# A change to a kernel

A Trainium2 kernel in raw Bass. Each change is traced through the code before it is run; then its result is given, and at the end why.

## The inputs

From the reference program:

~~~python
D_MODEL = 1024
BATCH = 1
SEQ = 128
DEPTH = 1
DEC_BATCH = 1
DEC_SEQ = 128
PAST_LEN = 128
GRID_W = 64
EPS = 1e-6
SSM_WIDTH = D_MODEL // 2
SSM_GROUP = 16
SSM_GROUPS = SSM_WIDTH // SSM_GROUP
SSM_STATE = 64
MLA_HEADS = 8
QK_NOPE = 64
QK_ROPE = 32
V_DIM = 64
Q_RANK = 384
KV_RANK = 256
MLA_WIDTH = MLA_HEADS * V_DIM
MIX_WIDTH = SSM_WIDTH + MLA_WIDTH
IN_WIDTH = SSM_WIDTH + Q_RANK + KV_RANK + QK_ROPE
IN_SPLITS = (SSM_WIDTH, SSM_WIDTH + Q_RANK, SSM_WIDTH + Q_RANK + KV_RANK)
ROPE_BASE = 10000.0
Q_BLOCK = 128
N_KEYS = 128
N_EXPERTS = N_KEYS * N_KEYS
PEER_HEADS = 8
PEER_TOPK = 16
KEY_DIM = 128
TOKEN_BLOCK = 128
kernel_name = "hymba_s5_mla_peer_prefix_dit"
F32 = jnp.float32
~~~

The reference program's inputs, by name, type and shape:

~~~text
x_prompt: float32 [1, 128, 1024]
x_sample: float32 [1, 128, 1024]
c: float32 [1, 1024]
cache_ckv: float32 [1, 1, 128, 256]
cache_krope: float32 [1, 1, 128, 32]
state_ssm: float32 [1, 1, 2, 2, 32, 64]
c_ctx: float32 [1024]
w_mod: float32 [1, 1024, 6144]
b_mod: float32 [1, 6144]
norm1: float32 [1, 1024]
w_in: float32 [1, 1024, 1184]
ssm_lam_re: float32 [1, 2, 32, 64]
ssm_lam_im: float32 [1, 2, 32, 64]
ssm_log_dt: float32 [1, 2, 32]
ssm_b_re: float32 [1, 2, 32, 64, 16]
ssm_b_im: float32 [1, 2, 32, 64, 16]
ssm_c_re: float32 [1, 2, 32, 16, 64]
ssm_c_im: float32 [1, 2, 32, 16, 64]
ssm_d: float32 [1, 512]
w_glu: float32 [1, 512, 512]
q_norm: float32 [1, 384]
w_uq: float32 [1, 384, 768]
kv_norm: float32 [1, 256]
w_uk: float32 [1, 256, 512]
w_uv: float32 [1, 256, 512]
w_out: float32 [1, 1024, 1024]
norm2: float32 [1, 1024]
w_query: float32 [1, 1024, 2048]
sub_keys: float32 [1, 8, 2, 128, 128]
u_table: float32 [1, 16384, 1024]
v_table: float32 [1, 16384, 1024]
final_norm: float32 [1024]
~~~

## The kernel

This version passes the check below. Parts that the changes do not touch are left out, as marked.

~~~python
import math
from contextlib import ExitStack
import numpy as np
import concourse.bass as bass
from concourse import mybir
F32 = mybir.dt.float32
U32 = mybir.dt.uint32
ALU = mybir.AluOpType
ACT = mybir.ActivationFunctionType
AX = mybir.AxisListType
P = 128
G = 2
D = 1024
KD = D // P
# ... lines 15 to 25 left out
QKV = QR + ROPE + KVR
HEADS = 8
QK = NOPE + ROPE
SCALE = QK ** -0.5
PH, TOPK, NKEYS = 8, 16, 128
HI = PH * 2
PICKS = PH * TOPK
BATCH = 4
# ... lines 34 to 39 stand in the diff
MAGIC = 12582912.0
INV_2PI = 1.0 / (2.0 * math.pi)
C1 = 6.28125
# ... lines 43 to 49 stand in the diff
PAGES += [("mod2a.0", 15), ("out1.1", 14), ("out0.0", 2), ("mod2a.1", 8), ("out1.0", 13), ("mod2a.2", 9), ("mod2a.3", 15), ("query0.0", 8), ("query0.1", 9)]
PAGES += [(f"mod2b.{i}", (15, 3)[i % 2]) for i in range(4)]
PAGES += [("query1.0", LATE2), ("query1.1", LATE), ("query2.0", 1), ("query2.1", 14), ("query3.0", 8), ("query3.1", 9)]
# ... lines 53 to 64 stand in the diff
    for pick in range(PICKS * G):
        if pick in arriving:
            queue.insert(0, (arriving[pick], None))
        page_, prior = queue.pop(0)
        rows.append(page_)
        before.append(prior)
        count[page_] = count.get(page_, 0) + 1
        uses.append(count[page_])
        if pick - 2 in ADDED:
            queue.append((rows[pick - 2], pick - 2))
        if pick not in ADDED and (page_ != 15 or pick >= 45):
            queue.append((page_, pick))
    return rows, before, uses
ADDED = [2, 5, 9, 13] + list(range(41, 96, 4))
def summed_rank(pick):
    return pick + 1 - added_rank(pick)
def added_rank(pick):
    return sum(p <= pick for p in ADDED)
# ... lines 83 to 109 left out
def layer(nc, x_prompt, x_sample, consts_in, powers_in, w_mod01, w_mod2, b_mod, w_in_u, w_in_qkv, bmat, cmat,
          w_glu, w_uq, kv_norm, w_ukv, w_out, w_query, keys, uv_table,
          final_norm, cache_ckv, cache_krope,
          y_prompt, y_sample, new_ckv, new_krope, new_ssm):
    plan = bank_plan()
    ROW, ROW_BEFORE, ROW_USE = row_plan()
    with ExitStack() as ctx:
        def sb(name, shape, dt=F32):
            return ctx.enter_context(nc.sbuf_tensor(name, shape, dt))
        def sem(name):
            return ctx.enter_context(nc.semaphore(name))
        WIN0 = 8 * PAGE
        Y0 = WIN0 + 128 + 4096
        Z0 = Y0 + 2 * DT * 6 * SP_
        TAB0 = Z0 + 2 * 4 * 8 * 2 * SL
        U0 = TAB0 + 2 * DT * SL
        MEM = U0 + 1024
        TOK1 = 15 * PAGE
# ... lines 128 to 133 stand in the diff
        mixT = hT
        modrow = sb("modrow", [P, 3, 512])
        brow = sb("brow", [P, 512])
        scol = sb("scol", [P, KD, 32])
        krope = sb("krope", [P, 3, ROPE])
        cqT1 = sb("cqT1", [P, QR])
        ones0 = sb("ones0", [P, 2 * SL])
# ... lines 141 to 147 stand in the diff
            cut[name] = consts[:, at:at + n]
            at += n
        ccol = cut["ccol"].rearrange("p (k g) -> p k g", k=KD)
        lam_sb, dcol, n1col, n2col, qncol, kvcol = (cut[k] for k in ("lam", "dcol", "n1col", "n2col", "qncol", "kvcol"))
        h0_sb = cut["h0"].rearrange("p (r a g) -> p r a g", r=2, g=G)
# ... lines 153 to 157 left out
        def part(n):
            o[0] += n
            return small[:, o[0] - n:o[0]]
        msx, rstd = part(2), part(2)
        ms_a, rstd_a = part(4), part(4)
        ms_2, rstd_2 = part(2), part(2)
        ms_f, rstd_f = part(2), part(2)
        rad4 = part(DT)
        hlast = part(2 * DT)
# ... lines 167 to 178 stand in the diff
            o[0] += n
            return mem[:, o[0] - n:o[0]]
        tops = part(64).rearrange("p (i n) -> p i n", i=4)
        topi = part(64).bitcast(U32).rearrange("p (i n) -> p i n", i=4)
        topf = part(64).rearrange("p (i n) -> p i n", i=4)
        best = part(UP).rearrange("p (a n) -> p a n", a=2)
        pos = part(UP).bitcast(U32).rearrange("p (a n) -> p a n", a=2)
# ... lines 186 to 191 stand in the diff
        o = [6 * PAGE]
        def early(n):
            o[0] += n
            return mem[:, o[0] - n:o[0]]
# ... lines 196 to 223 left out
        rt = mem[:, 11 * PAGE:11 * PAGE + 512].rearrange("p (i a d) -> p i a d", i=2, a=HEADS)
        far = mem[:, 6 * PAGE:8 * PAGE]
# ... lines 226 to 252 left out
        g2b = late[:, 2048:4096].rearrange("p (g n) -> p g n", g=G)
        fnb, out2 = late[:, 4096:5120], late[:, 5120:6144]
        keys_sb = page(10).rearrange("p (i n) -> p i n", i=HI)
        s_sb = [late[:, 4096 + 512 * u:4608 + 512 * u] for u in range(4)] + [yb[:, 1536:2048]]
        s_sb += [late[:, 512 * u:512 * u + 512] for u in range(UNITS - 5)]
# ... lines 258 to 261 left out
        diag = page(12)[:, 0:DEEP * P].rearrange("p (k n) -> p k n", k=DEEP)
        root_diag = [diag[:, DEEP - 1, :], cqT1[:, 0:P]]
        def row_of(pick):
            return page(ROW[pick])
        filled = [sem(f"bank{b}_filled") for b in range(8)]
        emptied = [sem(f"bank{b}_emptied") for b in range(8)]
        landed = {p: sem(f"page{p}_landed") for p in (0, 1, 2, 3, 4, 5, 6, 7, 8, 9, 13, 14, 15, LATE, LATE2)}
        uq_tail_in = sem("uq_tail_in")
        mod_used = sem("mod_used")
        consts_here, powers_in_, x_in, b_in, c_in, brow_in, late_in = (
            sem(n) for n in ("consts_here", "powers_here", "x_in", "b_in", "c_in", "brow_in", "late_in"))
        kvb_in, keys_in, fn_in, cache_in = (sem(n) for n in ("kvb_in", "keys_in", "fn_in", "cache_in"))
        act_step, dve_step, pool_step, pool_set = sem("act_step"), sem("dve_step"), sem("pool_step"), sem("pool_set")
        silu_ready, dt_ready, lrp_ready, mag_ready, arg_ready, sine_ready, coef_used = (
            sem(n) for n in ("silu_ready", "dt_ready", "lrp_ready", "mag_ready", "arg_ready", "sine_ready", "coef_used"))
        angle_ready, tab_ready, xpow_ready, x0_ready, lag0_ready, ypow_ready = (
            sem(n) for n in ("angle_ready", "tab_ready", "xpow_ready", "x0_ready", "lag0_ready", "ypow_ready"))
        sqx_ready, rstdx_ready, xn_ready = sem("sqx_ready"), sem("rstdx_ready"), sem("xn_ready")
        cols_ready = sem("cols_ready")
        sqa_ready, rstda_ready, latent_ready, ckv_ready, krope_ready = (
            sem(n) for n in ("sqa_ready", "rstda_ready", "latent_ready", "ckv_ready", "krope_ready"))
        rad4_ready, dec_ready, bu_ready, bu_used, prod_ready, v_ready, g_ready, qd_ready, qp_ready, last_ready = (
            sem(n) for n in ("rad4_ready", "dec_ready", "bu_ready", "bu_used", "prod_ready", "v_ready", "g_ready",
                             "qd_ready", "qp_ready", "last_ready"))
        sum_ready, out_used, cols2_ready, rootd_ready = (sem(n) for n in ("sum_ready", "out_used", "cols2_ready", "rootd_ready"))
        qkv_used, first_ready = sem("qkv_used"), sem("first_ready")
        ut_in, toep_in = ([sem(f"{n}_in{c}") for c in range(NC)] for n in ("ut", "toep"))
        y_ready, ysb_ready, ysh_ready, y_read, yg_ready, ygh_ready, ssm_ready = (
            sem(n) for n in ("y_ready", "ysb_ready", "ysh_ready", "y_read", "yg_ready", "ygh_ready", "ssm_ready"))
        q_ready, k_ready, nb_ready, exp_ready, rr_ready, probs_ready = (
            sem(n) for n in ("q_ready", "k_ready", "nb_ready", "exp_ready", "rr_ready", "probs_ready"))
        g1_ready, sq2_ready, rstd2_ready, h2_ready, g2_ready = (
            sem(n) for n in ("g1_ready", "sq2_ready", "rstd2_ready", "h2_ready", "g2_ready"))
        scores_ready, best_ready, gexp_ready, idx_ready, gates_ready = (
            sem(n) for n in ("scores_ready", "best_ready", "gexp_ready", "idx_ready", "gates_ready"))
        row_landed = {p: sem(f"row{p}_landed") for p in sorted(set(ROW))}
        dots_ready, gel_ready, wts_ready, diag_ready, row_free, row_added = (
# ... lines 299 to 306 stand in the diff
            return psum[:, plan[name][0], :]
        def wait_filled(eng, name):
            b, n = plan[name]
            eng.wait_ge(filled[b], n)
# ... lines 311 to 327 left out
        SRC |= {f"mod2{s}.{i}": w_mod2["ab".index(s), i] for s in "ab" for i in range(4)}
        SRC |= {f"in_u.{i}": w_in_u[:, PAGE * i:PAGE * i + PAGE] for i in range(2)}
        SRC |= {f"qkv.{i}": w_in_qkv[:, 3 * QKV * i:min(3 * i + 3, KD) * QKV] for i in range(3)}
        SRC |= {"uq": w_uq[:, 0:1920], "ukv": w_ukv, "glu": w_glu}
        SRC |= {f"out{n}.{i}": w_out[n][:, PAGE * i:PAGE * i + PAGE] for n in range(2) for i in range(2)}
        SRC |= {f"query{n}.{i}": w_query[n][:, PAGE * i:PAGE * i + PAGE] for n in range(4) for i in range(2)}
# ... lines 334 to 337 left out
        def _(sp):
            def wait_used(name):
                if name in MOD:
                    sp.wait_ge(mod_used, MOD.index(name) + 1)
                else:
                    wait_filled(sp, LAST_USE[name])
            def load(name):
# ... lines 345 to 349 left out
                sp.dma_start(page(at_)[:, 0:src.shape[1]], src).then_inc(landed[at_], 16)
            def inputs_to_chunks(c):
                wait_emptied(sp, f"u_{c}")
                for j in range(4):
                    sp.dma_start(ut[:, c, j, :], us[32 * j:32 * j + 32, :, c, :]).then_inc(ut_in[c], 16)
            def kernel_windows(c):
                wait_emptied(sp, "K")
                for j in range(4):
                    rows = kern[32 * j:32 * j + 32, c, :]
                    windows = bass.AP(rows.tensor, rows.offset, [list(rows.ap[0]), [SP_, STEP], [1, STEP * SP_]])
                    sp.dma_start(toep[:, c, j, :], windows).then_inc(toep_in[c], 16)
            sp.dma_start(consts[:, :], consts_in).then_inc(consts_here, 16)
            sp.dma_start(powers.rearrange("p a k -> p (a k)"), powers_in).then_inc(powers_in_, 16)
            sp.dma_start(bm.rearrange("p r a q -> p (r a q)"), bmat).then_inc(b_in, 16)
            for k in range(2):
                load(f"mod0.{k}")
            sp.dma_start(x[:, 0, :], x_prompt).then_inc(x_in, 16)
            sp.dma_start(x[:, 1, :], x_sample).then_inc(x_in, 16)
            for k in range(2, 6):
                load(f"mod0.{k}")
            sp.wait_ge(pool_set, 1)
            sp.dma_start(brow[0:12, :], b_mod).then_inc(brow_in, 16)
            load("mod0.6")
            load("mod0.7")
            sp.dma_start(cm.rearrange("p r a q -> p (r a q)"), cmat).then_inc(c_in, 16)
            load("in_u.0")
            load("in_u.1")
            sp.dma_start(krope[:, 1, :], cache_krope).then_inc(late_in, 16)
            wait_filled(sp, "xT_0_1")
            sp.dma_start(kvb, kv_norm.to_broadcast([P, KVR])).then_inc(kvb_in, 16)
# ... lines 380 to 383 left out
            sp.wait_ge(coef_used, 1)
            load("uq")
            sp.dma_start(page(0)[:, 1344:1728], w_uq[:, 1920:2304]).then_inc(uq_tail_in, 16)
# ... lines 387 to 395 left out
            sp.wait_ge(last_ready, 2 * NC)
            load("mod2a.0")
            sp.wait_ge(y_ready, 2)
            load("out1.1")
            load("out0.0")
            sp.wait_ge(y_ready, NC)
            for n in range(ORDER["mod2a.1"], ORDER["mod2b.0"]):
                load(PAGES[n][0])
            sp.dma_start(page(10), keys).then_inc(keys_in, 16)
            wait_filled(sp, "at0")
            sp.dma_start(att[1].ckvn[:, 0, :], cache_ckv).then_inc(cache_in, 16)
# ... lines 407 to 410 left out
            sp.wait_ge(sq2_ready, 1)
            load("query1.1")
            load("mod2b.3")
            for n in range(ORDER["query2.0"], len(PAGES)):
                load(PAGES[n][0])
            sp.wait_ge(best_ready, 8)
# ... lines 417 to 425 stand in the diff
        def _(pe):
            def start(name):
                b, n = plan[name]
                if n > 1:
# ... lines 430 to 461 left out
            def pair_step(s, i):
                name, j0 = f"mq2{s}", 2 * "ab".index(s)
# ... lines 464 to 496 left out
            def input_weights(c):
                if c == 0:
                    pe.wait_ge(xpow_ready, 1)
                for r in range(2):
                    out = start(f"W_{c}_{r}")
                    for a in range(8):
                        for e in range(2):
                            es = slice(64 * e, 64 * e + 64)
# ... lines 505 to 529 left out
            def s5_in(u):
# ... lines 531 to 535 left out
                for r in range(2):
                    for a in range(8):
                        d, j = a // 4, a % 4
                        for e in range(2):
                            es = slice(64 * e, 64 * e + 64)
# ... lines 541 to 544 left out
            def y_local(u):
# ... lines 546 to 549 left out
                for j in range(4):
                    for e in range(2):
                        es = slice(64 * e, 64 * e + 64)
                        pe.matmul(out[es, 64 * j:64 * j + 64], toep[es, u, j, :], ut[es, u, j, :], start=j == 0, stop=False,
                                  tile_position=(64 * e, 64 * e))
            def y_carried(u):
                pe.wait_ge(sum_ready, 2 * u + 2)
                out = psum[:, 4 + u % 2, :]
                for j in range(4):
                    for d in range(2):
                        a = 4 * d + j
                        for r in range(2):
                            for e in range(2):
                                es = slice(64 * e, 64 * e + 64)
# ... lines 564 to 668 left out
            def out_projection(g, half, ks, first=False, last=False):
                name = f"mix_{g}_{half}"
                out = start(name) if first else bank(name)
                for i, k in enumerate(ks):
                    arrived(f"out{half}.{k // 4}")
                    mixed = ygh[:, 1, k, :] if g and k < 4 else mixT[:, k, P * g:P * g + P]
                    mm = pe.matmul(out, mixed, weight(f"out{half}.{k // 4}", 512, 4)[:, k % 4, :],
                                   start=first and i == 0, stop=last and i == len(ks) - 1)
                if last:
# ... lines 678 to 737 left out
                score_parts(f"sc_0_0{'ab'[half]}", 0, range(2 * half, 2 * half + 2))
            def accumulate(pick):
                g, first, last = pick // PICKS, pick % PICKS == 0, pick % PICKS == PICKS - 1
                if first:
# ... lines 742 to 749 stand in the diff
                        finish(mm, f"acc_{g}_{half}")
                if not last:
                    mm.then_inc(row_free, 1)
                elif g == 0:
# ... lines 754 to 832 left out
            out_projection(0, 0, range(4), last=True)
            columns_turned()
            out_projection(0, 1, range(4), last=True)
# ... lines 836 to 854 left out
            for pick in range(PICKS * G):
# ... lines 856 to 883 left out
                elif pick == 41:
                    out_projection(1, 0, range(6, 8), last=True)
                elif pick in (42, 43):
                    out_projection(1, 1, range(2 * pick - 80, 2 * pick - 78), last=pick == 43)
# ... lines 888 to 921 left out
                if pick not in ADDED:
                    accumulate(pick)
        @block.scalar
        def _(act):
# ... lines 926 to 1064 left out
            def first_query(half):
                name, two = f"qry_0_0{'ab'[half]}", slice(2 * half, 2 * half + 2)
                evacuate(qryT[:, two, :], bank(name).rearrange("p (i n) -> p i n", i=4)[:, two, :], name)
            def first_scored(half):
                name, two = f"sc_0_0{'ab'[half]}", slice(256 * half, 256 * half + 256)
                evacuate(s_sb[0][:, two], bank(name)[:, two], name)
                wait_emptied(act, name)
                act.sem_inc(scores_ready, 1)
            def soft_exp(found, lo, n_):
                act.wait_ge(best_ready, found)
# ... lines 1075 to 1082 stand in the diff
                    step(act.activation(inner, s_, ACT.Square, scale=math.sqrt(CUBE)))
                    step(act.activation(inner, inner, ACT.Identity, scale=s_, bias=s_))
                    step(act.activation(inner, inner, ACT.Tanh, scale=ROOT))
                    step(act.activation(half_dot, s_, ACT.Copy, scale=0.5))
                    act.activation(gel[:, cut_], inner, ACT.Identity, scale=half_dot, bias=half_dot).then_inc(gel_ready, 1)
                else:
# ... lines 1089 to 1096 stand in the diff
                act.wait_ge(wts_ready, pick + 1)
                if pick >= DEEP and pick - DEEP not in ADDED:
                    act.wait_ge(row_free, summed_rank(pick - DEEP))
                act.activation(diag[:, slot, :], ident, ACT.Copy, scale=wts[:, cut_]).then_inc(diag_ready, 1)
            act.wait_ge(consts_here, 16)
# ... lines 1102 to 1189 left out
            for pick in range(PICKS * G):
# ... lines 1191 to 1218 left out
                elif pick in BY_TANH:
                    two = 2 * BY_TANH.index(pick)
# ... lines 1221 to 1255 left out
                elif pick == 86:
                    scored(1, 3)
                elif pick in (104, 105, 106, 107):
                    spread_evac("g2", (pick - 104) // 2, pick % 2, g2b[:, (pick - 104) // 2, :], g2_ready)
# ... lines 1260 to 1272 stand in the diff
            def step(ins):
                n[0] += 1
                ins.then_inc(pool_step, 1)
                pool.wait_ge(pool_step, n[0])
# ... lines 1277 to 1282 left out
            step(pool.tensor_tensor(pair_sel.rearrange("p (j g) -> p j g", j=2), ident[:, 0:64].rearrange("p (j c) -> p j c", j=2)[:, :, 0:G],
                                    ident[:, 64:128].rearrange("p (j c) -> p j c", j=2)[:, :, 0:G], ALU.add))
# ... lines 1285 to 1287 left out
            def inverse_root(out, src, width, sem_, count, signal):
                pool.wait_ge(sem_, count)
                for lo, hi, w in width:
                    step(pool.tensor_scalar(src[:, lo:hi], src[:, lo:hi], 1.0 / w, EPS, ALU.mult, ALU.add))
                pool.tensor_tensor(out, src, half_neg[:, 0:src.shape[1]], ALU.pow).then_inc(signal, 1)
            inverse_root(rstd, msx, [(0, 2, D)], sqx_ready, 2, rstdx_ready)
# ... lines 1294 to 1300 left out
            for e in range(2):
                es = slice(64 * e, 64 * e + 64)
# ... lines 1303 to 1310 left out
            def s5_sums(u):
# ... lines 1312 to 1319 left out
                for r, op in ((0, ALU.add), (1, ALU.subtract)):
# ... lines 1321 to 1323 left out
            def s5_turns(u):
# ... lines 1325 to 1327 left out
                for r in range(2):
                    pool.wait_ge(qp_ready, 2 * u + 2)
                    pool.tensor_tensor(view(u, r), view(u, r), view(u, 2 + r), ALU.add).then_inc(sum_ready, 1)
            def s5_last(u):
                pool.wait_ge(sum_ready, 2 * u + 2)
                hl = hlast.rearrange("p (d r c j) -> p d r c j", d=2, r=2, c=NC)
# ... lines 1334 to 1339 stand in the diff
                    else:
                        wait_filled(pool, "at1")
                elif page_ == 3:
                    pool.wait_ge(mod_used, MOD.index("mod2b.3") + 1)
                elif page_ in (4, 5):
                    pool.wait_ge(qkv_used, page_ - 3)
                elif page_ in (2, 13):
                    pool.wait_ge(out_used, 1 + (2, 13).index(page_))
                elif page_ == 0:
                    wait_filled(pool, "q_1_1")
                elif page_ in (6, 7):
                    pool.wait_ge(sq2_ready, 2)
                elif page_ in (1, 14):
# ... lines 1353 to 1355 left out
            def gather(pick):
                if pick == 0:
                    pool.wait_ge(first_ready, 1)
                elif pick == 1 or pick % BATCH == 0:
                    pool.wait_ge(idx_ready, pick // BATCH + 1)
                if ROW_BEFORE[pick] is None:
                    available(ROW[pick], pick)
                elif ROW_BEFORE[pick] in ADDED:
# ... lines 1364 to 1369 stand in the diff
            for u in range(NC):
                if u + 1 < NC:
                    s5_sums(u + 1)
                if u == 1:
# ... lines 1374 to 1380 left out
            inverse_root(rstd_2[:, 0:1], ms_2[:, 0:1], [(0, 1, D)], sq2_ready, 1, rstd2_ready)
            for pick in range(PICKS * G):
                gather(pick)
                if pick == 4:
                    inverse_root(rstd_a[:, 2:4], ms_a[:, 2:4], [(0, 1, QR), (1, 2, KVR)], sqa_ready, 4, rstda_ready)
                if pick == 53:
# ... lines 1387 to 1397 stand in the diff
            step(pool.tensor_scalar(ms_f[:, 1:2], ms_f[:, 1:2], 1.0 / D, ms_low, ALU.mult, ALU.add))
            pool.tensor_tensor(rstd_f[:, 1:2], ms_f[:, 1:2], half_neg[:, 0:1], ALU.pow).then_inc(rstdf_ready, 1)
        @block.vector
        def _(dve):
# ... lines 1402 to 1406 left out
            def tt(out, a, b, op):
                step(dve.tensor_tensor(out, a, b, op))
# ... lines 1409 to 1412 left out
            tt(lr, lre, dtv, ALU.mult)
            dve.wait_ge(powers_in_, 16)
            dve.tensor_tensor(mag, powers, by_power(lr), ALU.mult).then_inc(lrp_ready, 1)
            tt(turns, lim, dtv, ALU.mult)
            step(dve.tensor_scalar(kturn, turns, INV_2PI, MAGIC, ALU.mult, ALU.add))
            step(dve.tensor_scalar(kturn, kturn, MAGIC, None, ALU.subtract))
            step(dve.scalar_tensor_tensor(turns, kturn, -C1, turns, ALU.mult, ALU.add))
            step(dve.scalar_tensor_tensor(turns, kturn, -C2, turns, ALU.mult, ALU.add))
            step(dve.tensor_scalar(turns, turns, INV_2PI, None, ALU.mult))
            def wrap(s, c, ready):
                step(dve.tensor_scalar(c, s, MAGIC, MAGIC, ALU.add, ALU.subtract))
                tt(s, s, c, ALU.subtract)
                dve.scalar_tensor_tensor(c, s, -1.0, s, ALU.mult, ALU.max).then_inc(ready, 1)
            tt(sang, powers, by_power(turns), ALU.mult)
            wrap(sang, cang, arg_ready)
            tt(t0, lre, lre, ALU.mult)
            tt(t1, lim, lim, ALU.mult)
            tt(t0, t0, t1, ALU.add)
# ... lines 1431 to 1433 left out
            tt(cang, cang, mag, ALU.mult)
            tt(sang, sang, mag, ALU.mult)
            step(dve.tensor_scalar(am1, cang[:, :, 8], -1.0, None, ALU.add))
            tt(t0, am1, lre, ALU.mult)
            tt(t1, sang[:, :, 8], lim, ALU.mult)
            tt(t0, t0, t1, ALU.add)
            tt(fre, t0, rden, ALU.mult)
            tt(t0, sang[:, :, 8], lre, ALU.mult)
            tt(t1, am1, lim, ALU.mult)
            tt(t0, t0, t1, ALU.subtract)
            tt(fim, t0, rden, ALU.mult)
# ... lines 1445 to 1447 left out
            tt(cre, ar4, wide(fre), ALU.mult)
            tt(ct, ai4, wide(fim), ALU.mult)
            tt(cre, cre, ct, ALU.subtract)
            tt(cim, ai4, wide(fre), ALU.mult)
            tt(ct, ar4, wide(fim), ALU.mult)
            tt(cim, cim, ct, ALU.add)
# ... lines 1454 to 1462 left out
            for r, op in ((0, ALU.subtract), (1, ALU.add)):
                tt(xrow[:, r], by_row(bm, r), steps_back(cre), ALU.mult)
                tt(sparer, by_row(bm, 1 - r), steps_back(cim), ALU.mult)
# ... lines 1466 to 1471 left out
            tt(tabs[:, 1, :, :], turns.unsqueeze(2).to_broadcast([P, DT, SL]), chunk_no.unsqueeze(1).to_broadcast([P, DT, SL]), ALU.mult)
            s_, c_ = tabs[:, 1, :, :], tabs[:, 0, :, :]
            step(dve.tensor_scalar(c_, s_, MAGIC, MAGIC, ALU.add, ALU.subtract))
            wait_filled(dve, "mcol")
            mc = bank("mcol").rearrange("p (q j c) -> p c q j", q=4, j=4)
            for half in range(2):
                ks = slice(4 * half, 4 * half + 4)
                step(dve.scalar_tensor_tensor(acol[:, :, ks], mc[:, 0:G, :, 2 + half], 1.0,
                                              n1col[:, ks].unsqueeze(1).to_broadcast([P, G, 4]), ALU.add, ALU.mult))
# ... lines 1481 to 1484 left out
            for g in range(G):
                for k in range(4):
                    ins = dve.tensor_scalar(hT[:, k, P * g:P * g + P], bank(f"xT_{g}_0")[:, P * k:P * k + P],
                                            acol[:, g, k:k + 1], bcol[:, g, k:k + 1], ALU.mult, ALU.add)
                    if k == 3:
                        empties(ins, f"xT_{g}_0")
            tt(s_, s_, c_, ALU.subtract)
# ... lines 1492 to 1495 left out
            tt(ya, mat(cm, 0), lag_re, ALU.mult)
            tt(spare, mat(cm, 1), lag_im, ALU.mult)
            dve.tensor_tensor(ya, ya, spare, ALU.subtract).then_inc(ypow_ready, 1)
            dve.wait_ge(ypow_ready, 1)
            tt(yb_, mat(cm, 1), lag_re, ALU.mult)
            tt(spare, mat(cm, 0), lag_im, ALU.mult)
# ... lines 1502 to 1513 left out
            def s5_scans(u):
# ... lines 1515 to 1518 left out
                for r in range(2):
                    dve.wait_ge(v_ready, 2 * u + r + 1)
                    dve.tensor_tensor_scan(work[u][:, 2 * r + 1, :], dec[:, u % 2, :, :].rearrange("p a n -> p (a n)"),
                                           work[u][:, 2 * r, :], 0.0, ALU.mult, ALU.add).then_inc(g_ready, 1)
# ... lines 1523 to 1529 left out
            def skip(c):
                dve.wait_ge(ysh_ready, c + 1)
                for g in range(G):
                    ins = dve.scalar_tensor_tensor(yT[:, c, g, :].rearrange("p (n s) -> p n s", s=STEP),
                                                   us[:, ::-1, c, CHUNKS * g:CHUNKS * g + CHUNKS].rearrange("p s n -> p n s"), dcol[:, c:c + 1],
                                                   psum[:, 4 + c % 2, 256 + P * g:256 + P * g + P].rearrange("p (n s) -> p n s", s=STEP),
                                                   ALU.mult, ALU.add)
                ins.then_inc(y_read, 1)
            def gated(g):
                dve.wait_ge(ygh_ready, 1)
                wait_emptied(dve, f"glu{g}")
                dve.scalar_tensor_tensor(ygh[:, 1, :, :] if g else mixT[:, 0:4, 0:P], th, 1.0, ygh[:, g, :, :],
                                         ALU.add, ALU.mult).then_inc(ssm_ready, 1)
            def softmax_max(g, q):
                a = att[g]
                some = slice(a.per * q, a.per * q + a.per)
# ... lines 1546 to 1556 left out
            def residual(g, half):
                name, cut_ = f"mix_{g}_{half}", slice(512 * half, 512 * half + 512)
                dve.wait_ge(g1_ready, 2 * g + 2)
                wait_filled(dve, name)
                empties(dve.tensor_tensor(tmpB[g][:, cut_], bank(name), g1b[g][:, cut_], ALU.mult), name)
                wait_emptied(dve, name)
                tt(x[:, g, cut_], x[:, g, cut_], tmpB[g][:, cut_], ALU.add)
            def norm_columns():
# ... lines 1565 to 1568 left out
                for half in range(2):
                    ks = slice(4 * half, 4 * half + 4)
                    step(dve.tensor_copy(bcol[:, :, ks], sc[:, 0:G, :, 2 + half]))
                    step(dve.scalar_tensor_tensor(acol[:, :, ks], sc[:, 0:G, :, half], 1.0, bcol[:, :, ks], ALU.add, ALU.add))
                    tt(acol[:, :, ks], acol[:, :, ks], n2col[:, ks].unsqueeze(1).to_broadcast([P, G, 4]), ALU.mult)
# ... lines 1574 to 1577 left out
            def normed_first():
                wait_filled(dve, "h2T_0_0")
                for k in range(4):
                    ins = dve.tensor_scalar(hT[:, k, 0:P], bank("h2T_0_0")[:, P * k:P * k + P], acol[:, 0, k:k + 1], bcol[:, 0, k:k + 1],
                                            ALU.mult, ALU.add)
                    if k == 3:
                        empties(ins, "h2T_0_0")
            def square_sum(g):
                dve.tensor_tensor_reduce(out=tmpB[g], in0=x[:, g, :], in1=x[:, g, :], scale=1.0, scalar=0.0,
                                         op0=ALU.mult, op1=ALU.add, accum_out=ms_2[:, g:g + 1]).then_inc(sq2_ready, 1)
                dve.wait_ge(sq2_ready, g + 1)
            def rotary(dst, src, tmp, heads, tail):
# ... lines 1590 to 1596 left out
                tail(dve.tensor_tensor(dst, tmp[:, 0], tmp[:, 1], ALU.add))
# ... lines 1598 to 1603 left out
            def tables_first(u, heads):
                dve.wait_ge(scores_ready, heads[1] if u == 0 else SCORED.index(u) + 1)
                tables = slice(2 * heads[0], 2 * heads[1])
                keys_ = [s_sb[u][:, NKEYS * r:NKEYS * r + NKEYS] for r in range(2 * heads[0], 2 * heads[1])]
                top8(keys_, s2, tops[:, tables], topi[:, tables], 0)
            def tables_second(heads):
                lo, hi = heads
                n_, tables = hi - lo, slice(2 * lo, 2 * hi)
# ... lines 1612 to 1615 left out
                step(dve.tensor_tensor(cand[:, lo:hi].rearrange("p a (i j) -> p a i j", i=TOPK),
                                       pair[:, :, 0, :].unsqueeze(3).to_broadcast(wide),
                                       pair[:, :, 1, :].unsqueeze(2).to_broadcast(wide), ALU.add))
# ... lines 1619 to 1639 left out
            def top8(rows, spare, out_v, out_i, first_):
                for r, row in enumerate(rows):
                    last = dve.max(out_v[:, r, first_:first_ + 8], row)
                step(last)
                for r, row in enumerate(rows):
                    last = dve.max_index(out_i[:, r, first_:first_ + 8], out_v[:, r, first_:first_ + 8], row)
                    if first_ == 0:
                        last = dve.match_replace(spare[:, r, :], out_v[:, r, 0:8], row, LOW)
                step(last)
            def gates(u):
                return gate[:, UP * u:UP * u + UP].rearrange("p (a n) -> p a n", a=2)
            def number(u, heads=(0, 2), ranks=(0, TOPK)):
# ... lines 1652 to 1660 left out
                for a in range(lo, hi):
# ... lines 1662 to 1665 left out
                    step(dve.tensor_reduce(numbers[:, a, :, 0:m], spot, AX.X, ALU.add))
                ids = idx[:, UP * u:UP * u + UP].rearrange("p (a n) -> p a n", a=2)[:, lo:hi, first_:end]
                step(dve.scalar_tensor_tensor(ids, numbers[:, lo:hi, 0, 0:m], float(NKEYS), numbers[:, lo:hi, 1, 0:m], ALU.mult, ALU.add))
                dve.sem_inc(idx_ready, (hi - lo) * m // BATCH)
            def normalise(u, part_, heads=(0, 2)):
                lo, hi = heads
                g_, n_ = gates(u)[:, lo:hi], hi - lo
                dve.wait_ge(gexp_ready, part_ + 1)
                step(dve.tensor_reduce(ssum[:, 0:n_], g_, AX.X, ALU.add))
# ... lines 1675 to 1685 stand in the diff
            def add_row(pick):
# ... lines 1687 to 1693 stand in the diff
                    dve.wait_ge(row_added, rank - 1)
                    ins = dve.scalar_tensor_tensor(side, row, weight_, side, ALU.mult, ALU.add)
                ins.then_inc(row_added, 1)
            def prompt_experts():
                dve.wait_ge(g2_ready, 2)
                for half in range(2):
                    name, cut_ = f"acc_0_{half}", slice(512 * half, 512 * half + 512)
                    wait_filled(dve, name)
                    dve.wait_ge(row_added, len(ADDED))
                    empties(dve.tensor_tensor(out2[:, cut_], bank(name), side[:, half, :], ALU.add), name)
                    wait_emptied(dve, name)
                    tt(out2[:, cut_], out2[:, cut_], g2b[:, 0, cut_], ALU.mult)
                    tt(x[:, 0, cut_], x[:, 0, cut_], out2[:, cut_], ALU.add)
                dve.tensor_tensor_reduce(out=out2, in0=x[:, 0, :], in1=x[:, 0, :], scale=1.0, scalar=0.0,
                                         op0=ALU.mult, op1=ALU.add, accum_out=ms_f[:, 0:1]).then_inc(sqf_ready, 1)
                dve.wait_ge(sqf_ready, 1)
            def finish_prompt():
                dve.wait_ge(rstdf_ready, 1)
                dve.wait_ge(fn_in, 16)
                dve.scalar_tensor_tensor(h[:, 0, :], x[:, 0, :], rstd_f[:, 0:1], fnb, ALU.mult, ALU.mult).then_inc(y_out_ready, 1)
            def sample_half(half):
                name, cut_ = f"acc_1_{half}", slice(512 * half, 512 * half + 512)
                dve.wait_ge(g2_ready, 4)
                wait_filled(dve, name)
# ... lines 1718 to 1738 stand in the diff
            s5_products(1)
            s5_scans(0)
            s5_turns(0)
            s5_products(2)
# ... lines 1743 to 1765 left out
            dve.scalar_tensor_tensor(first_idx, topi[:, 0, 0:1], float(NKEYS), topi[:, 1, 0:1], ALU.mult, ALU.add).then_inc(first_ready, 1)
# ... lines 1767 to 1772 left out
            for pick in range(PICKS * G):
                product(pick)
                if pick - 2 in ADDED:
# ... lines 1776 to 1787 left out
                elif pick in FIRST_SEARCH:
                    search(1, FIRST_SEARCH.index(pick))
# ... lines 1790 to 1796 left out
                elif pick == 46:
                    residual(1, 1)
                    square_sum(1)
                elif pick == PICKS + 23:
# ... lines 1801 to 1808 stand in the diff
                    at_, left = divmod(pick - first_, every)
                    if left == 0 and 0 <= at_ < 10:
# ... lines 1811 to 1816 stand in the diff
    inv = (1.0 / (np.float32(base) ** (np.arange(0, half, 2, dtype=np.float32) / np.float32(half)))).astype(np.float32)
    row = (np.arange(tokens) // grid).astype(np.float32)[:, None] * inv
    col = (np.arange(tokens) % grid).astype(np.float32)[:, None] * inv
    ang = np.concatenate([row, row, col, col], axis=-1)
    sign = np.where((np.arange(ROPE) // (ROPE // 4)) % 2 == 0, -1.0, 1.0)
    return np.stack([np.cos(ang), np.sin(ang) * sign], axis=1).astype(np.float32)
# ... lines 1823 to 1829 left out
def with_zeros(a):
    return np.ascontiguousarray(np.stack([np.zeros_like(a), a], axis=-1)).reshape(P, -1)
# ... lines 1832 to 1841 left out
    return np.eye(P, dtype=np.float32).reshape(P, 2, STEP, SP_).transpose(0, 2, 1, 3).reshape(P, P)
def modulation_steps(w):
    w = np.asarray(w).reshape(KD, P, 12, 512)
    first = w[:, :, 0:8].reshape(KD, P, 2, 2048).transpose(2, 0, 1, 3)
    last = w[:, :, 8:12].reshape(4, 2, P, 2, 2, 512).transpose(3, 0, 2, 1, 4, 5).reshape(2, 4, P, 2048)
    return first, last
# ... lines 1848 to 1851 left out
def kernel(**inputs):
    import concourse.bacc as bacc
    from concourse.bass_utils import run_bass_kernel_spmd as run
    a = {k: np.asarray(v) for k, v in inputs.items()}
    ldt = np.repeat(a["ssm_log_dt"][0][:, :, None], SN, axis=2)
    w_in = a["w_in"][0]
    w_mod01, w_mod2 = modulation_steps(a["w_mod"][0])
    columns = {
        "ccol": np.stack([a["c_ctx"], a["c"][0]], axis=1).reshape(KD, P, G).transpose(1, 0, 2).reshape(P, KD * G),
        "lam": np.concatenate([by_unit(v) for v in (a["ssm_lam_re"][0], a["ssm_lam_im"][0], ldt)], axis=1),
# ... lines 1862 to 1869 left out
    arrays = {
        "x_prompt": a["x_prompt"][0], "x_sample": a["x_sample"][0],
        "consts_in": np.concatenate([columns[k] for k, _ in CONSTS], axis=1),
        "powers_in": lag_powers(), "w_mod01": w_mod01, "w_mod2": w_mod2, "b_mod": a["b_mod"][0].reshape(12, 512),
        "w_in_u": by_partition(w_in[:, 0:SSM], SSM)[0],
        "w_in_qkv": by_partition(np.concatenate([w_in[:, SSM:SSM + QR], w_in[:, SSM + QR + KVR:], w_in[:, SSM + QR:SSM + QR + KVR]],
                                                axis=1), QKV)[0],
        "bmat": np.concatenate([by_state(a[k][0]) for k in ("ssm_b_re", "ssm_b_im")], axis=1),
        "cmat": np.concatenate([by_state(a[k][0].transpose(0, 1, 3, 2)) for k in ("ssm_c_re", "ssm_c_im")], axis=1),
        "w_glu": by_partition(a["w_glu"][0], SSM)[0],
        "w_uq": by_partition(a["w_uq"][0], 384).transpose(1, 0, 2).reshape(P, 6 * 384), "kv_norm": a["kv_norm"],
        "w_ukv": by_partition(np.concatenate([a["w_uk"][0], a["w_uv"][0]], axis=0), 512)[0],
        "w_out": by_partition(a["w_out"][0], 512),
        "w_query": by_partition(a["w_query"][0], 512),
        "keys": a["sub_keys"][0].reshape(HI, NKEYS, P).transpose(2, 0, 1),
        "uv_table": np.concatenate([a["u_table"][0], a["v_table"][0]], axis=1), "final_norm": a["final_norm"][None],
        "cache_ckv": a["cache_ckv"][0, 0], "cache_krope": a["cache_krope"][0, 0],
# ... lines 1887 to 1893 stand in the diff
    r = run(nc, [arrays], core_ids=[0]).results[0]
    return (r["y_prompt"].reshape(1, P, D), r["y_sample"].reshape(1, P, D), r["new_ckv"].reshape(1, 1, P, KVR),
            r["new_krope"].reshape(1, 1, P, ROPE), r["new_ssm"].reshape(1, 1, 2, 2, SG, SN))
~~~

## The check

Each version is built for the chip and then run in the instruction-level simulator with its race detector on. The run must end, and the outputs must be finite and agree with the reference within bounds. A version can fail by a data race, a semaphore race, a deadlock, NaN or inf, wrong values, a read of memory that it has not written, or a refusal by the build. The simulator fills memory that was never written with NaN and refuses most reads of bytes that still belong to an earlier tile. The race detector takes semaphore waits and drains, with what follows from them, as order. Queue order serves between TensorE's matmuls and transposes, except in the row-tile case below; on another engine it does not order a compute instruction's write after an earlier compute instruction's read, whatever the distance. It also counts as data races, when nothing orders them, two engines on one PSUM bank and 32-partition quadrant, reads included; two matmuls from different row tiles of one tiling mode into one bank and quadrant; and two Pool instructions in which different Q7 cores both read or both write the same 16 partitions, the cores being counted from each operand's start partition. A wait on an engine's compute instruction covers its earlier compute instructions. Most reads of SBUF or PSUM bytes last written under another tensor's name are refused, padding included.

## Change 1, to the kernel above

~~~diff
--- before.py
+++ after.py
@@ -34,6 +34,7 @@
 NB = PICKS // BATCH
 NU = G * NB
 DEEP = 12
+SLOTS = 16
 UNITS = 8
 UP = PICKS * G // UNITS
 PAGE = 2048
@@ -43,7 +44,8 @@
 C2 = 2.0 * math.pi - C1
 LOW = -3.0e38
 TWO_PI = 6.283185
-LATE, LATE2 = 16, 17
+LATE, LATE2, SPARE = 16, 17, 18
+RING = 4096
 PAGES = [(f"mod0.{k}", (0, 1, 2, 3, 4, 5, 0, 1)[k]) for k in range(8)]
 PAGES += [("in_u.0", 2), ("in_u.1", 3), ("qkv.0", 4), ("qkv.1", 5), ("qkv.2", 0), ("mod1.0", 1), ("uq", 6), ("ukv", 7)]
 PAGES += [(f"mod1.{k}", 1 + k % 3) for k in range(1, 8)] + [("glu", 3), ("out0.1", 1)]
@@ -53,12 +55,12 @@
 ORDER = {name: n for n, (name, _) in enumerate(PAGES)}
 SCORED = [0, 0, 1, 2, 4, 5, 3, 6, 7]
 BY_TANH = [28, 29, 30, 31]
-DIRECT = [PICKS * G - 2, PICKS * G - 1]
+LAST = PICKS * G - 1
 CUBE, ROOT = 0.044715, math.sqrt(2.0 / math.pi)
 FIRST_SEARCH = [15, 16, 17, 18, 20, 21, 22, 24, 25, 27]
 SEARCH = {2: (54, 1), 3: (77, 2)} | {u: (32 * u - 30, 2) for u in range(4, 8)}
 def row_plan():
-    free = [15, 3, 4, 5, 2, 13]
+    free = [SPARE, 15, 3, 4, 5, 2, 13]
     arriving = {11: 0, 45: 15, 54: 6, 55: 7, 86: 1, 87: 14, 92: 8}
     rows, before, uses, queue = [], [], [], [(p, None) for p in free]
     count = {}
@@ -128,6 +130,7 @@
         mem = sb("mem", [P, MEM])
         late = sb("late", [P, 6176])
         yb = sb("yb", [P, 2048])
+        spare_page = sb("spare_page", [P, PAGE])
         x = sb("x", [P, G, D])
         h = sb("h", [P, G, D])
         hT = sb("hT", [P, KD, G * P])
@@ -141,7 +144,7 @@
         half_neg = sb("half_neg", [P, 4])
         half_pi = sb("half_pi", [P, 1])
         consts = sb("consts", [P, sum(n for _, n in CONSTS)])
-        small = sb("small", [P, 807])
+        small = sb("small", [P, 821])
         psum = ctx.enter_context(nc.psum_tensor("psum", [P, 8, 512], F32))
         cut, at = {}, 0
         for name, n in CONSTS:
@@ -167,12 +170,13 @@
         pair_sel = part(4)
         acol, bcol = part(G * KD).rearrange("p (g k) -> p g k", g=G), part(G * KD).rearrange("p (g k) -> p g k", g=G)
         mx, nb, rs, rr = part(8), part(8), part(8), part(8)
-        dots, gel, wts = part(DEEP), part(DEEP), part(DEEP)
+        dots, gel, wts = part(SLOTS), part(SLOTS), part(SLOTS)
         krt = part(2 * ROPE).rearrange("p (i a d) -> p i a d", i=2, a=1)
         ssum, rsum = part(2), part(2)
         idx = part(PICKS * G).bitcast(U32)
         gate = part(PICKS * G)
         first_idx = part(1).bitcast(U32)
+        last_idx = part(2).bitcast(U32)
         inner, half_dot = part(1), part(1)
         o = [12 * PAGE + DEEP * P]
         def part(n):
@@ -186,6 +190,8 @@
         halves = part(2 * UP).bitcast(U32).rearrange("p (a r n) -> p a r n", a=2, r=2)
         halvesf, numbers = (part(2 * UP).rearrange("p (a r n) -> p a r n", a=2, r=2) for _ in range(2))
         def page(n):
+            if n == SPARE:
+                return spare_page[:, :]
             if n >= LATE:
                 return late[:, PAGE * (n - LATE):PAGE * (n - LATE) + PAGE]
             return mem[:, PAGE * n:PAGE * n + PAGE]
@@ -299,8 +305,8 @@
             sem(n) for n in ("dots_ready", "gel_ready", "wts_ready", "diag_ready", "row_free", "row_added"))
         sqf_ready, rstdf_ready, y_out_ready, stored = sem("sqf_ready"), sem("rstdf_ready"), sem("y_out_ready"), sem("stored")
         ckv_stored, ssm_stored = sem("ckv_stored"), sem("ssm_stored")
-        rows_scaled, low_summed, low_squared, low_normed = sem("rows_scaled"), sem("low_summed"), sem("low_squared"), sem("low_normed")
-        low_out = sem("low_out")
+        low_summed, low_squared, low_normed, low_out = sem("low_summed"), sem("low_squared"), sem("low_normed"), sem("low_out")
+        last_u_landed, last_idx_ready = sem("last_u_landed"), sem("last_idx_ready")
         ms_low = msx[:, 0:1]
         block = ctx.enter_context(nc.Block())
         def bank(name):
@@ -417,9 +423,10 @@
             sp.dma_start(fnb, final_norm.to_broadcast([P, D])).then_inc(fn_in, 16)
             sp.wait_ge(y_out_ready, 1)
             sp.dma_start(y_prompt, h[:, 0, :]).then_inc(stored, 16)
+            sp.wait_ge(low_out, 1)
             sp.wait_ge(y_out_ready, 2)
-            sp.dma_start(y_sample[:, 512:D], h[:, 1, 512:D]).then_inc(stored, 16)
-            sp.wait_ge(stored, 3 * 16)
+            sp.dma_start(y_sample, h[:, 1, :]).then_inc(stored, 16)
+            sp.wait_ge(stored, 2 * 16)
             sp.wait_ge(ckv_stored, 2 * 16)
             sp.wait_ge(ssm_stored, 16)
         @block.tensor
@@ -742,8 +749,8 @@
                     for half in range(2):
                         start(f"acc_{g}_{half}")
                 pe.wait_ge(diag_ready, summed_rank(pick))
-                for half in range(1 if pick in DIRECT else 0, 2):
-                    ends = pick == DIRECT[0] - 1 if g == 1 and half == 0 else last
+                for half in range(1 if pick == LAST else 0, 2):
+                    ends = pick == LAST - 1 if g == 1 and half == 0 else last
                     mm = pe.matmul(bank(f"acc_{g}_{half}"), diag[:, pick % DEEP, :],
                                    row_of(pick)[:, D + 512 * half:D + 512 * half + 512], start=first, stop=ends)
                     if ends:
@@ -1075,8 +1082,8 @@
                 cut_ = gate[:, lo:lo + n_]
                 act.activation(cut_, cut_, ACT.Exp).then_inc(gexp_ready, 1)
             def weigh(pick):
-                slot = pick % DEEP
-                cut_ = slice(slot, slot + 1)
+                slot, scalar = pick % DEEP, pick % SLOTS
+                cut_ = slice(scalar, scalar + 1)
                 act.wait_ge(dots_ready, pick + 1)
                 if pick in BY_TANH:
                     s_ = dots[:, cut_]
@@ -1089,8 +1096,8 @@
                     act.activation(gel[:, cut_], dots[:, cut_], ACT.Gelu_apprx_tanh).then_inc(gel_ready, 1)
                 act.wait_ge(gates_ready, pick // BATCH + 1)
                 act.wait_ge(gel_ready, pick + 1)
-                if pick - DEEP in ADDED:
-                    act.wait_ge(row_added, added_rank(pick - DEEP))
+                if pick - SLOTS in ADDED:
+                    act.wait_ge(row_added, added_rank(pick - SLOTS))
                 act.activation(wts[:, cut_], gel[:, cut_], ACT.Copy, scale=gate[:, pick:pick + 1]).then_inc(wts_ready, 1)
                 if pick in ADDED:
                     return
@@ -1260,13 +1267,11 @@
                 for u, (first_, every) in SEARCH.items():
                     if pick == first_ + 9 * every:
                         soft_exp(2 * u + 2, UP * u, UP)
-            act.wait_ge(low_summed, len(DIRECT))
+            act.wait_ge(low_summed, 1)
             act.activation(h[:, 1, 0:512], x[:, 1, 0:512], ACT.Square, accum_out=ms_low).then_inc(low_squared, 1)
             act.wait_ge(low_normed, 1)
             act.wait_ge(rstdf_ready, 2)
             act.activation(h[:, 1, 0:512], out2[:, 0:512], ACT.Copy, scale=rstd_f[:, 1:2]).then_inc(low_out, 1)
-            act.wait_ge(low_out, 1)
-            act.dma_start(y_sample[:, 0:512], h[:, 1, 0:512]).then_inc(stored, 16)
         @block.gpsimd
         def _(pool):
             n = [0]
@@ -1334,6 +1339,8 @@
                 for r in range(2):
                     pool.tensor_copy(hl[:, :, r, u, :], view(u, r)[:, :, 0, CHUNKS].rearrange("p (d j) -> p d j", d=2)).then_inc(last_ready, 1)
             def available(page_, pick):
+                if page_ == SPARE:
+                    return
                 if page_ == 15:
                     if pick < 45:
                         pool.wait_ge(mod_used, MOD.index("mod2b.2") + 1)
@@ -1364,6 +1371,14 @@
                     pool.wait_ge(row_added, added_rank(ROW_BEFORE[pick]))
                 else:
                     pool.wait_ge(row_free, summed_rank(ROW_BEFORE[pick]))
+                if pick == LAST:
+                    halves_of_rows = uv_table.rearrange("n (s d) -> (n s) d", s=2)
+                    pool.wait_ge(last_idx_ready, 2)
+                    pool.indirect_dma_start(row_of(pick)[:, 0:D], None, halves_of_rows,
+                                            bass.IndirectOffsetOnAxis(ap=last_idx[:, 0:1], axis=0)).then_inc(last_u_landed, 16)
+                    pool.indirect_dma_start(row_of(pick)[:, D:2 * D], None, halves_of_rows,
+                                            bass.IndirectOffsetOnAxis(ap=last_idx[:, 1:2], axis=0)).then_inc(row_landed[ROW[pick]], 16)
+                    return
                 pool.indirect_dma_start(row_of(pick), None, uv_table,
                                         bass.IndirectOffsetOnAxis(ap=idx[:, pick:pick + 1] if pick else first_idx, axis=0)).then_inc(row_landed[ROW[pick]], 16)
             s5_sums(0)
@@ -1387,11 +1402,6 @@
                     inverse_root(rstd_2[:, 1:2], ms_2[:, 1:2], [(0, 1, D)], sq2_ready, 2, rstd2_ready)
                 if pick == 4 * (NB + 8):
                     inverse_root(rstd_f[:, 0:1], ms_f[:, 0:1], [(0, 1, D)], sqf_ready, 1, rstdf_ready)
-            for pick in DIRECT:
-                low = row_of(pick)[:, D:D + 512]
-                pool.wait_ge(g2_ready, 4)
-                pool.wait_ge(row_landed[ROW[pick]], 16 * ROW_USE[pick])
-                pool.tensor_tensor(low, low, g2b[:, 1, 0:512], ALU.mult).then_inc(rows_scaled, 1)
             pool.wait_ge(low_squared, 1)
             step(pool.tensor_scalar(ms_low, ms_low, 1.0 / D, EPS, ALU.mult, ALU.add))
             pool.wait_ge(sqf_ready, 2)
@@ -1675,11 +1685,18 @@
                 step(dve.reciprocal(rsum[:, 0:n_], ssum[:, 0:n_]))
                 step(dve.tensor_tensor(g_, g_, rsum[:, 0:n_].unsqueeze(2).to_broadcast([P, n_, TOPK]), ALU.mult))
                 dve.sem_inc(gates_ready, n_ * BATCH)
+            def last_row_halves():
+                dve.wait_ge(idx_ready, NU)
+                for i in range(2):
+                    dve.tensor_scalar(last_idx[:, i:i + 1], idx[:, LAST:LAST + 1], 2.0, float(i), ALU.mult, ALU.add).then_inc(last_idx_ready, 1)
             def product(pick):
-                slot, row = pick % DEEP, row_of(pick)
+                slot, row = pick % SLOTS, row_of(pick)
                 if pick % PICKS == 0:
                     dve.wait_ge(h2_ready, pick // PICKS + 1)
-                dve.wait_ge(row_landed[ROW[pick]], 16 * ROW_USE[pick])
+                if pick == LAST:
+                    dve.wait_ge(last_u_landed, 16)
+                else:
+                    dve.wait_ge(row_landed[ROW[pick]], 16 * ROW_USE[pick])
                 dve.tensor_tensor_reduce(out=row[:, 0:D], in0=row[:, 0:D], in1=h[:, pick // PICKS, :],
                                          scale=1.0, scalar=0.0, op0=ALU.mult, op1=ALU.add,
                                          accum_out=dots[:, slot:slot + 1]).then_inc(dots_ready, 1)
@@ -1687,7 +1704,7 @@
                 rank = added_rank(pick)
                 dve.wait_ge(wts_ready, pick + 1)
                 row = row_of(pick)[:, D:2 * D].rearrange("p (a n) -> p a n", a=2)
-                weight_ = wts[:, pick % DEEP:pick % DEEP + 1]
+                weight_ = wts[:, pick % SLOTS:pick % SLOTS + 1]
                 if rank == 1:
                     ins = dve.tensor_scalar(side, row, weight_, None, ALU.mult)
                 else:
@@ -1718,21 +1735,22 @@
                 empties(dve.tensor_tensor(out2[:, cut_], bank(name), g2b[:, 1, cut_], ALU.mult), name)
                 wait_emptied(dve, name)
                 tt(x[:, 1, cut_], x[:, 1, cut_], out2[:, cut_], ALU.add)
-            def add_low(pick):
-                n = DIRECT.index(pick) + 1
-                dve.wait_ge(rows_scaled, n)
-                dve.wait_ge(wts_ready, pick + 1)
-                dve.scalar_tensor_tensor(x[:, 1, 0:512], row_of(pick)[:, D:D + 512], wts[:, pick % DEEP:pick % DEEP + 1], x[:, 1, 0:512],
+            def finish_sample():
+                low = row_of(LAST)[:, D:D + 512]
+                dve.wait_ge(g2_ready, 4)
+                dve.wait_ge(row_landed[ROW[LAST]], 16 * ROW_USE[LAST])
+                tt(low, low, g2b[:, 1, 0:512], ALU.mult)
+                sample_half(0)
+                dve.wait_ge(wts_ready, LAST + 1)
+                dve.scalar_tensor_tensor(x[:, 1, 0:512], low, wts[:, LAST % SLOTS:LAST % SLOTS + 1], x[:, 1, 0:512],
                                          ALU.mult, ALU.add).then_inc(low_summed, 1)
-                dve.wait_ge(low_summed, n)
-            def finish_sample():
-                for pick in DIRECT:
-                    add_low(pick)
-                dve.tensor_tensor(out2[:, 0:512], x[:, 1, 0:512], fnb[:, 0:512], ALU.mult).then_inc(low_normed, 1)
                 sample_half(1)
                 high = x[:, 1, 512:D]
                 dve.tensor_tensor_reduce(out=out2[:, 512:D], in0=high, in1=high, scale=1.0, scalar=0.0,
                                          op0=ALU.mult, op1=ALU.add, accum_out=ms_f[:, 1:2]).then_inc(sqf_ready, 1)
+                dve.wait_ge(low_summed, 1)
+                dve.wait_ge(fn_in, 16)
+                dve.tensor_tensor(out2[:, 0:512], x[:, 1, 0:512], fnb[:, 0:512], ALU.mult).then_inc(low_normed, 1)
                 dve.wait_ge(rstdf_ready, 2)
                 dve.scalar_tensor_tensor(h[:, 1, 512:D], high, rstd_f[:, 1:2], fnb[:, 512:D], ALU.mult, ALU.mult).then_inc(y_out_ready, 1)
             s5_products(0)
@@ -1801,8 +1819,6 @@
                     prompt_experts()
                 elif pick == PICKS + 51:
                     finish_prompt()
-                elif pick == DIRECT[0]:
-                    sample_half(0)
                 if pick in (26, 27, 28, 29):
                     softmax_max(1, pick - 26)
                 for u, (first_, every) in SEARCH.items():
@@ -1811,6 +1827,8 @@
                         search(u, at_)
                     elif pick == first_ + 9 * every + 2:
                         normalise(u, u + 1)
+                        if u == UNITS - 1:
+                            last_row_halves()
             finish_sample()
 def rope_tables(tokens=P, grid=64, base=10000.0):
     half = ROPE // 2
@@ -1887,7 +1905,7 @@
     }
     arrays = {k: np.ascontiguousarray(v) for k, v in arrays.items()}
     outs = {"y_prompt": (P, D), "y_sample": (P, D), "new_ckv": (P, KVR), "new_krope": (P, ROPE), "new_ssm": (2 * 2 * TILES, P)}
-    nc = bacc.Bacc("TRN2", target_bir_lowering=False, num_devices=1)
+    nc = bacc.Bacc("TRN2", target_bir_lowering=False, num_devices=1, dynamic_dma_scratch_size=RING)
     aps = {k: nc.dram_tensor(k, v.shape, F32, kind="ExternalInput").ap() for k, v in arrays.items()}
     aps |= {k: nc.dram_tensor(k, s, F32, kind="ExternalOutput").ap() for k, s in outs.items()}
     layer(nc, **aps)
~~~

### Trace

1. The hunks in order.
   - Constants: `SLOTS = 16`, `SPARE` = 18, `RING = 4096`. `DIRECT` (two picks) becomes `LAST` = 255. `row_plan` gains `SPARE` at the head of `free`.
   - Memory: a new tensor `spare_page` [128, 2048]; `small` goes 807 to 821; `dots`, `gel`, `wts` go 12 to 16 columns; `last_idx` has 2 columns; `page(18)` maps to `spare_page`.
   - Semaphores: `rows_scaled` goes; `last_u_landed` and `last_idx_ready` come.
   - SP: one whole `y_sample` store after `low_out` and `y_out_ready` 2; `stored` is awaited at 32.
   - TensorE: only pick 255 skips half 0, and `acc_1_0` ends at pick 254.
   - ScalarE: `weigh` uses two slot numbers; its tail waits `low_summed` at 1, and its store goes.
   - Pool: `available(SPARE)` returns; pick 255 is gathered by two DMAs; the scaling loop goes.
   - VectorE: `last_row_halves`, `product` with a new wait for pick 255, `add_row` slots, `finish_sample` rewritten.
   - Build: `dynamic_dma_scratch_size=RING`.

2. Space. `small` needs 3*4 + 2 = 14 more columns, and 807 + 14 = 821. The tensors grow by 8192 + 56 = 8248 bytes per partition. The Trainium skill's SBUF page puts the descriptor scratch at 16 KiB; at 4096 bytes it would return 12288, more than the growth. Whether the smaller ring suffices for the gathers is not settled by a printed line.

3. Page plan. The first picks take SPARE, 15, 3, 4, 5, 2, 13. Pick 0 requeues SPARE, so pick 7 gets SPARE with prior 0 and waits `row_free` at `summed_rank(0)` = 1. Pick 1 takes page 15 and does not requeue it; `available(15, 1)` still waits on `mod2b.2`. Pick 11 takes page 0 by arrival. `spare_page` has no writer before pick 0's gather, so returning at once is sound. `row_landed` is built from `set(ROW)` and so includes 18, and `page` tests SPARE before `n >= LATE`. Closed.

4. Do 16 scalar slots suffice? From pick 92 the cycle holds SPARE, 3, 4, 5, 2, 13, 0, 15, 6, 7, 1, 14, 8: 13 pages. `product(pick)` overwrites `dots[pick % 16]`, last read for pick-16. Its own row landed only after an older pick's row was freed, about 13 back, whose `row_free` follows its gelu and its weight. A distance of 16 exceeds 13. For `wts`, an ADDED pick's reader on VectorE is covered by `if pick - SLOTS in ADDED` with `row_added`. A diagonal's reader on ScalarE is covered by `row_free` waits for `pick - DEEP` in earlier weighs. `diag` itself keeps `pick % DEEP` and that wait. Closed.

5. Index halves. Unit 7 has (194, 2): its last search step is pick 212, and `normalise` runs at 214, followed by `last_row_halves`. `idx_ready` reaches 256/4 = 64 = `NU`, so its wait is met by increments already issued. Each index is 2*idx + i, at most 32767, exact in fp32. Each of the two writes increments `last_idx_ready`, and Pool waits for 2. The view `n (s d) -> (n s) d` has rows of 1024, with U at 2n and V at 2n+1. Closed.

6. The two DMAs of pick 255. The U half signals `last_u_landed` 16; the V half, `row_of(pick)[:, D:2 * D]`, signals `row_landed[ROW[255]]`. The count `16 * ROW_USE[255]` still matches, one increment per use. Both overwrite a page whose earlier pick was awaited through `row_free`, so the writes are ordered after old readers.

7. Who waits for V? VectorE's `finish_sample` has `dve.wait_ge(row_landed[ROW[LAST]], 16 * ROW_USE[LAST])` ahead of `tt(low, low, ...)`. That protects columns D to D+511 for VectorE. TensorE reads D+512 to 2D-1 in `accumulate(255)`: `range(1, 2)` gives half 1, `row_of(pick)[:, D + 512 * half:...]`. What orders that read?

8. Followed backward. `accumulate(255)` waits `pe.wait_ge(diag_ready, summed_rank(pick))`. `diag_ready` for 255 comes from `weigh(255)`, which waits `dots_ready` 256, `gates_ready`, `gel_ready`, `wts_ready` and the older `row_free`. `dots_ready` 256 comes from `product(255)`. Before the change that waited `row_landed`, covering the whole row. Now its branch for `pick == LAST` waits only `last_u_landed` 16, and the `row_landed` wait sits in the `else`.

9. Could another path cover V? VectorE's wait for V stands after the product loop, so the increment for dot 255 precedes it. Nothing TensorE or ScalarE waits for in pick 255 comes from after that wait: of the two, only ScalarE awaits `low_summed`, in its tail, after `weigh(255)`. The Pool's DMA order is no cover either: the Trainium skill's DMA page says two DMAs through one engine or queue are not ordered in completion, and only the full semaphore shows that data landed. The V gather is even issued after the U gather. The printed body of `accumulate`, from its `diag_ready` wait to its matmul, has no `row_landed` wait. Lines 888 to 921 before its call are left out, but they are untouched, from a version in which the dot product already covered the row.

10. So the V write, partitions 0 to 127 and columns 1536 to 2047 of the page, and the `acc_1_1` matmul of pick 255 have no semaphore between them. On a lucky schedule V may land during the dot product and the gelu, giving right values, but a detector that for this pair counts only waits and drains, with what follows from them, still sees it.

11. The rest of the tail. `sample_half(0)` waits for `acc_1_0`, finished at pick 254. `low` is scaled after its landing and in columns TensorE does not read for 255. `low_summed` is waited before `low_normed`. `out2[:, 0:512]` is rewritten after `sample_half(0)` stepped. ScalarE's second write of `h[:, 1, 0:512]` follows `rstdf_ready` 2, which follows `low_squared`. SP waits `low_out` and `y_out_ready` 2 before the whole-row store, and `stored` totals 32 from two stores. No wait lacks its increment here.

12. Weighing. The slots, page plan, indices and tail ordering close. The small descriptor ring is an unresolved risk at build or run time. The unguarded read of the last row's V half by TensorE exists on every schedule, since no chain of waits reaches it. The forecast is a data race between the second gather of pick 255 and the final `acc_1_1` matmul.

Verdict before the run: it fails with a data race (chance of passing: 8 in 100).

### Result

The version failed with a data race.

~~~text
RaceCondition: Single-core race (core 0)
READ(mem) without proper synchronization with prior op WRITE(mem) that updates row15_landed to 304, but this READ only waited on row15_landed >= 288. The prior op is SDMA packets on SWDGE queue 0 (qPoolDynamic) engines 0,1,2,3,4,5,6,7,8,9,10,11,12,13,14,15 (#256 on engine 0).
Prior Instruction I-6478 :  PL DMACopy out=[dt.float32@mem_set+31744:[[34112, 128], [1, 1024]]] in=[dt.float32@uv_table_set:[[1024, 32768], [1, 1024]], dt.uint32@small_set+814:[[821, 128], [1, 1]], R[Pool_last_index_6476]] queue=qPoolDynamic mode=Copy oob_is_err=True cce_op=AluOpType.bypass single_packet=False ant_dge_precooked=False  update:S[row15_landed]+=16
Current Instruction I-2806 :  PE Matmult wait:S[diag_ready]>=238 out=[dt.float32@psum_set+1536:[[4096, 128], [1, 512]]] in=[dt.float32@mem_set+32256:[[34112, 128], [1, 512]], dt.float32@mem_set+24960:[[34112, 128], [1, 128]]] start_tensor_calc=False stop_tensor_calc=True tile_size=(128, 128) tile_position=(0, 0)  update:S[bank3_filled]++1
~~~

## Trying a fix

Steps 7 to 10 found this fault. The write at `mem_set+31744` is pick 255's V gather (15 * 2048 + 1024), raising `row15_landed` to 304; TensorE's `acc_1_1` matmul reads from 32256, holding only `diag_ready` 238 (256 - 18) and `row15_landed` 288. Here TensorE itself can await 304.

~~~diff
--- before.py
+++ after.py
@@ -750,4 +750,6 @@
                         start(f"acc_{g}_{half}")
                 pe.wait_ge(diag_ready, summed_rank(pick))
+                if pick == LAST:
+                    pe.wait_ge(row_landed[ROW[pick]], 16 * ROW_USE[pick])
                 for half in range(1 if pick == LAST else 0, 2):
                     ends = pick == LAST - 1 if g == 1 and half == 0 else last
~~~

The new wait asks for 16 * 19 = 304, the full count of the V gather, before TensorE reads the row. Pool issues that gather without needing the final matmul, so no cycle arises. VectorE already waits for its own half, whose columns are disjoint. No space or semaphore is added. The remaining risk is a fault in the rewritten tail, such as the scaling of `low` or the whole store, that this stop hid. Chance of passing: 88 in 100.

The patched version passed the check.

The run confirms that the wait of TensorE for the V gather closes the race, and that nothing behind it fails in the simulator; the patched version was not run on a chip. The patch cures the fault. The read needs that landing, so no order is excess. The dot product still waits for the U half alone, and no part of the change is given up. `finish_sample` already has its own wait, so no other printed place needs mending.

## Why change 1 failed

The deciding rule is in the Trainium skill's DMA page: queue and engine do not order the landing of two DMAs, and only the full semaphore increment shows that data has landed. A wait for the U gather therefore says nothing of the V gather, and VectorE's own wait for the V gather orders nothing for TensorE here, because no increment that TensorE awaits for pick 255 comes after it.

Before the change one gather filled the whole row, and `product` waited for `row_landed`. The chain from dot product to diagonal carried that order to TensorE for both halves. On a chip, the version without the wait could multiply the diagonal by old bytes of the page and give wrong values (not run).

The trace in hindsight. The forecast of the trace was right. Steps 7 to 9 decided it. Step 10 misstates "the V write, partitions 0 to 127 and columns 1536 to 2047": the gather writes page columns 1024 to 2047, and 1536 to 2047 is the part that the matmul reads. Step 9 leaned partly on lines left out before `accumulate` is called; the message confirms that no covering wait stood there. Step 2's open doubt about the 4096-byte ring is settled for the build and the simulator only, since the patched version keeps `RING` and passes.

To carry over. When one DMA is split into two with separate semaphores, list every reader of each half, on every engine, and check that its chain of waits still reaches the semaphore of the half that it reads.
